# A change to a kernel

A Trainium2 kernel in raw Bass. Each change is traced through the code before it is run; then its result is given, and at the end why.

## The inputs

From the reference program:

~~~python
D_MODEL = 1024
BATCH = 1
SEQ = 128
DEPTH = 2
DEC_BATCH = 1
DEC_SEQ = 512
PAST_LEN = 128
GRID_W = 64
ROPE_BASE = 10000.0
NORM_EPS = 1e-6
NEG_INF = -1e30
QBLOCK = 128
N_BRANCH = 4
BRANCH_W = 256
RET_H = 4
RET_DK = 64
RET_DV = 64
RET_CHUNK = 128
WIN_HQ = 4
WIN_HKV = 2
WIN_HD = 64
WINDOW = 128
WIN_BLOCK = 128
DIFF_H = 4
DIFF_D = 32
DIFF_DV = 2 * DIFF_D
MLA_H = 4
MLA_NOPE = 64
MLA_ROPE = 32
MLA_V = 64
MLA_QRANK = 256
MLA_KVRANK = 128
D_FF = 2816
CONV_W = 3
IN_SPLITS = (RET_H * RET_DK, RET_H * RET_DK, RET_H * RET_DV, RET_H * RET_DV, WIN_HQ * WIN_HD, WIN_HKV * WIN_HD, WIN_HKV * WIN_HD, DIFF_H * 2 * DIFF_D, DIFF_H * 2 * DIFF_D, DIFF_H * DIFF_DV, MLA_QRANK, MLA_KVRANK, MLA_ROPE)
IN_WIDTH = sum(IN_SPLITS)
kernel_name = 'hybrid_diffusion_step'
~~~

The reference program's inputs, by name, type and shape:

~~~text
x_prompt: float32 [1, 128, 1024]
x_sample: float32 [1, 512, 1024]
state_ret: float32 [1, 2, 2, 4, 64, 64]
cache_win_k: float32 [1, 2, 128, 2, 64]
cache_win_v: float32 [1, 2, 128, 2, 64]
cache_diff_k: float32 [1, 2, 128, 4, 64]
cache_diff_v: float32 [1, 2, 128, 4, 64]
cache_mla_ckv: float32 [1, 2, 128, 128]
cache_mla_krope: float32 [1, 2, 128, 32]
c: float32 [1, 1024]
c_ctx: float32 [1024]
w_mod: float32 [2, 1024, 6144]
b_mod: float32 [2, 6144]
g_mix: float32 [2, 1024]
w_in: float32 [2, 1024, 2720]
ret_decay: float32 [2, 2, 4]
win_sink: float32 [2, 4]
diff_lambda: float32 [2, 4, 32]
g_diff: float32 [2, 64]
g_mla_q: float32 [2, 256]
w_mla_uq: float32 [2, 256, 384]
g_mla_kv: float32 [2, 128]
w_mla_ukv: float32 [2, 128, 512]
w_branch: float32 [2, 4, 256, 1024]
w_gate: float32 [2, 1024, 4096]
b_gate: float32 [2, 4096]
w_out: float32 [2, 1024, 1024]
g_ffn: float32 [2, 1024]
w_up: float32 [2, 1024, 5632]
b_up: float32 [2, 5632]
w_conv: float32 [2, 3, 5632]
b_conv: float32 [2, 5632]
w_down: float32 [2, 2816, 1024]
g_final: float32 [1024]
~~~

## The kernel

This version passes the check below. Parts that the changes do not touch are left out, as marked.

~~~python
import math
from contextlib import ExitStack
import numpy as np
import concourse.bass as bass
from concourse import mybir
F32 = mybir.dt.float32
F32R = mybir.dt.float32r
ACT = mybir.ActivationFunctionType
ALU = mybir.AluOpType
AX = mybir.AxisListType
P = 128
D = 1024
KD = D // P
DEPTH = 2
CTX = 128
LAT = 512
TOK = CTX + LAT
T = TOK // P
NL = LAT // P
HALF = TOK // 2
PAST = 128
KEYS = TOK + PAST
# ... lines 23 to 26 left out
FFT = D_FF // P
# ... lines 28 to 31 left out
BANK = 512
PADDED = TOK + 2
# ... lines 34 to 55 left out
    at, where = 0, {}
# ... lines 57 to 88 left out
MOD_ORDER = [i for p in range(4) for i in (p, p + 4)] + list(range(8, 24))
def weight_units():
    mod = iter(MOD_ORDER)
# ... lines 92 to 99 left out
    units += mods(2) + gate(3, 0) + mods(1) + gate(3, 1) + gate(3, 2) + gate(3, 3)
# ... lines 101 to 116 stand in the diff
    return 16 * sum(unit_loads(v) for v in range(u % RAW, u + 1, RAW))
# ... lines 118 to 126 left out
    n, at = br - 1, 8 + 5 * (br - 1)
    gate = lambda c: ("gate", 16 * n + c)
    branch = lambda c: ("branch", 16 * n + c)
    mod, row = (lambda k: ("mod", at + k)), (lambda k: ("mod_row", at + k))
# ... lines 131 to 156 left out
    return next(i for i, step in enumerate(FILL[br]) if ("gate", 16 * (br - 1) + 4 * mp + 3) in step)
# ... lines 158 to 172 left out
def build(nc, a, outs):
# ... lines 174 to 176 left out
    with ctx:
        slab = nc.alloc_sbuf_tensor("slab", [P, (nc.sbuf_usable_end - 1344) // 4], F32)
        top = [1536]
        def at(name, shape, dtype=F32, offset=None):
            size = int(np.prod(shape[1:])) * 4
            if offset is None:
                offset = top[0]
                top[0] += (size + 31) // 32 * 32
            assert offset + size <= nc.sbuf_usable_end - 64, (name, offset + size)
            return nc.alloc_sbuf_tensor_at(name, shape, dtype, offset=offset)
        x = at("x", [P, KD, TOK])
        h_hi, h_lo = at("h_hi", [P, KD, TOK], F32R), at("h_lo", [P, KD, TOK], F32R)
        raw = [at(f"raw{i}", [P, 2048]) for i in range(RAW)]
        w_hi = [at(f"w_hi{i}", [P, 2048], F32R) for i in range(WS)]
        w_lo = [at(f"w_lo{i}", [P, 2048], F32R) for i in range(WS)]
        const = at("const", [P, n_const])
        ones = at("ones", [P, P])
        vcol = at("vcol", [P, 317])
        cond = at("cond", [P, 16])
        cond_c = at("cond_c", [P, KD, 34])
        mod = at("mod", [P, 48, 2])
        scl = at("scl", [P, 2, KD, 2])
# ... lines 199 to 213 left out
        st5 = at("st5", [P, 4, 20])
        stat = at("stat", [P, 7, 8])
        eps_c = at("eps_c", [P, 1])
        token = at("token", [P, 1])
        BASE = (top[0] + 31) // 32 * 32
        Z0, Z1, TMP, PR, PTR, OR, FM, OTR = (BASE + b for b in (0, 10240, 20480, 26624, 36864, 41984, 47104, 69632))
        NT = BASE + 53760
# ... lines 221 to 256 left out
        rows = at("rows", [P, 4, P], offset=OTR + 17920)
        dlam = at("dlam", [P, 4, 32], offset=OTR + 19968)
        mod_row = at("mod_row", [P, 2, 256], offset=OTR + 17920)
        gs = at("gs", [P, 4, HALF], offset=TMP)
# ... lines 261 to 272 stand in the diff
        FB = BASE + 61632
# ... lines 274 to 280 left out
        crow = at("crow", [16, P], offset=BASE + 49152)
        def c(name, lo=0, hi=None):
            s, n = where[name]
            return const[:, s + lo:s + (n if hi is None else hi)]
        ident = c("ident")
        ps = ctx.enter_context(nc.psum_tensor("ps", [P, 8 * BANK], F32))
        def state_of(r, n):
            return state0[:, r] if n == (0, NL - 1)[r] else states[:, r, n]
        def bank(b, lo=0, hi=BANK):
# ... lines 290 to 299 stand in the diff
            return ap.rearrange("p (a n) -> p a n", a=2)
        BMOD, GMIX, GFFN, BGATE, BUP, BCONV, GDIFF, WCONV = 0, 48, 56, 64, 96, 140, 184, (185, 229, 273)
        class Signal:
# ... lines 303 to 313 stand in the diff
        mod_mm, (row_done, mod_t) = Signal("mod_product", 24), (Signal(n, 20) for n in ("mod_row_ready", "mod_transposed"))
        mod_done, scl_done = Signal("mod_ready", 20), Signal("scale_ready", 5)
        start_sq = Signal("start_squares")
# ... lines 317 to 323 stand in the diff
        g_mm, g_out = Signal("gate_chunk_product", 48), Signal("gate_chunk_ready", 48)
# ... lines 325 to 345 left out
        MLA_ITEMS = 4 + 1 + T + 2 + 4 + (T + 1) + 4
# ... lines 347 to 353 stand in the diff
# ... lines 354 to 357 left out
        vstep, vstart = Signal("vector_step"), Signal("vector_start")
        def counts(li):
            def now(sig, k):
                assert k > 0
                return li * sig.per + k
# ... lines 363 to 411 left out
        TAIL = 6 * BANK + 256
# ... lines 413 to 449 left out
        def unit_cols(u):
            _, k, n = unit_shape[u]
            return k * n
        unit_shape = [(kind,) + {"mod": (8, 256), "uq": (2, 384), "ukv": (1, 512), "gate": (8, 256),
                                 "out": (8, 256), "up": (8, 256), "in": (4, G_COLS[i[0]][1] if kind == "in" else 0),
                                 "down": (UP_GROUPS[i[0]][1] if kind == "down" else 0, 256)}[kind]
# ... lines 456 to 462 stand in the diff
                return low_ready(SPLITS.index(u))
# ... lines 464 to 466 left out
        def parts_released(s):
            kind, i, _ = UNITS[SPLITS[s]]
            if kind == "in":
                return (z_mm, T * (i[0] + 1)) if i[1] else (half_mm, i[0] + 1)
            if kind == "gate":
# ... lines 472 to 478 stand in the diff
                issuer.dma_start(dst, src).then_inc(rows_in.sem, 16)
# ... lines 480 to 492 left out
        def _(sp):
            def load_small(li):
# ... lines 495 to 509 left out
                for r in range(2):
# ... lines 511 to 519 stand in the diff
# ... lines 520 to 547 left out
            sp.wait_ge(y_out.sem, 16 * T)
        @block.gpsimd
        def _(pool):
            for li in range(DEPTH):
# ... lines 552 to 567 stand in the diff
                    pe.wait_ge(xin_done.sem, k - 2)
# ... lines 569 to 575 stand in the diff
                now = counts(li)
                def raw_unit(kind, i=0):
                    u = UNITS.index((kind, i, False))
                    pe.wait_ge(raw_loaded[u % RAW].sem, now(raw_loaded[u % RAW], loaded_count(u)))
                    _, k, n = unit_shape[u]
                    return raw[u % RAW][:, 0:k * n].rearrange("p (k n) -> p k n", k=k)
                def split_unit(kind, i):
                    u = UNITS.index((kind, i, True))
                    s = SPLITS.index(u)
# ... lines 585 to 591 stand in the diff
                            ins = mm(out, w_at(w_hl[wi]), at_(x_hl[xi]), start=first and q == 0, stop=final and q == 2)
                    return ins
                def mod_unit(i):
                    w = raw_unit("mod", i)
                    pe.wait_ge(row_done.sem, now(row_done, i - 4))
                    c0 = mod_col(i)
                    for k in range(KD):
                        q0 = 32 * (k % 4)
# ... lines 600 to 606 stand in the diff
                        w = raw_unit("mod", i)
                        for k in range(KD):
                            q0 = 32 * (k % 4)
                            last = mm(ps[q0:q0 + 32, c0:c0 + 256], cond_c[:, k, 2 - 2 * second:34 - 2 * second], w[:, k, :],
                                      start=second == 0 and k < 4, stop=second == 1 and k >= 4)
                        last.then_inc(mod_mm.sem, 1)
# ... lines 613 to 619 stand in the diff
                    pe.wait_ge(row_done.sem, now(row_done, i - 3))
                    pe.wait_ge(mod_done.sem, now(mod_done, i - 4))
# ... lines 622 to 630 left out
                def spread_rstd():
# ... lines 632 to 634 left out
                    last.then_inc(bc_mm.sem, 1)
# ... lines 636 to 642 stand in the diff
                    for q, t in enumerate(PART_TILES[part]):
                        last = mm(bank(6 + part, q * P, q * P + P), ones[:], diag[:, t, :], start=True, stop=True)
                    last.then_inc(bc_mm.sem, 1)
                def in_product(g, between=None, behind=()):
                    n, base = G_COLS[g][1], Z_BASE[g]
                    for half in range(2):
                        w_hl = split_unit("in", (g, half))
                        sweep = 4 if half == 0 else 2 if g == 0 else 0
                        steps = [(k4, t) for k4 in range(sweep) for t in range(T)] + [(k4, t) for t in range(T) for k4 in range(sweep, 4)]
                        for k4, t in steps:
                            k = 4 * half + k4
                            if g == 0 and t == 0:
                                pe.wait_ge(h_done.sem, now(h_done, k + 1))
                            b = (base + t) % 8
                            if k == 0 and g in (1, 4) and b < 2:
                                pe.wait_ge(z_done.sem, now(z_done, T * (g - 1) + b + 1))
                            if k == 0 and g == 5:
                                pe.wait_ge(z_done.sem, now(z_done, 3 * T + b + 1 if b < 5 else 4 * T + b - 4))
                            for q, (xi, wi) in enumerate(((0, 0), (0, 1), (1, 0))):
                                last = mm(bank(b, 0, n), (h_hi, h_lo)[xi][:, k, t * P:(t + 1) * P], w_hl[wi][:, k4, :],
                                          start=k == 0 and q == 0, stop=k == KD - 1 and q == 2)
                            if k == KD - 1:
# ... lines 665 to 672 stand in the diff
                                between(0)
# ... lines 674 to 713 left out
                def attention(br):
                    head0 = 4 * T * (br - 1)
                    for i in range(STEPS):
# ... lines 717 to 774 left out
                        for item in filling(br, i)[1:]:
# ... lines 776 to 794 stand in the diff
# ... lines 795 to 987 left out
                for q, (m, part) in enumerate(OUT_TILES):
                    if m % 2 == 0 and part != 1:
                        out_w[m // 2] = split_unit("out", m // 2)
                    if part is None:
                        b = 2 * (m % 2)
                        if m >= 2:
# ... lines 994 to 1005 stand in the diff
                        if m == 0:
# ... lines 1007 to 1017 stand in the diff
# ... lines 1018 to 1023 left out
                    for k in range(KD):
                        for part in range(2):
                            last = product3([bank(s4 + 2 * part, 0, HALF), bank(s4 + 2 * part + 1, 0, HALF)], w_hl,
                                            lambda w: w[:, k, part * P:(part + 1) * P], (h_hi[:, k], h_lo[:, k]), halves,
# ... lines 1028 to 1061 stand in the diff
                    b = 2 * (m % 4)
# ... lines 1063 to 1112 left out
        def _(sc):
            act_ = nc.scalar.activation
# ... lines 1115 to 1121 stand in the diff
                now = counts(li)
                one = slice(li, li + 1)
                nxt = [0]
                def round_unit():
                    s = nxt[0]
                    nxt[0] += 1
# ... lines 1128 to 1150 stand in the diff
                def take_row(i):
                    sc.wait_ge(mod_mm.sem, now(mod_mm, i + 1))
                    sc.wait_ge(mod_t.sem, now(mod_t, i - 5))
                    act_(mod_row[:, i % 2, :], ps[:, mod_col(i):mod_col(i) + 256], ACT.Copy).then_inc(row_done.sem, 1)
                def take_pair_row(p):
# ... lines 1156 to 1173 stand in the diff
                        sc.wait_ge(ss_mm.sem, counts(li - 1)(ss_mm, 3))
# ... lines 1175 to 1201 stand in the diff
                        sc.wait_ge(z_mm.sem, now(z_mm, T * g + t + 1))
                        dst = z5[:, t, :] if g == 5 else z[{1: 1, 4: 1}.get(g, 0)][:, t, :]
                        act_(dst, bank((b0 + t) % 8, 0, n), ACT.Copy).then_inc(z_done.sem, 1)
# ... lines 1205 to 1419 left out
                for m in range(2, KD):
# ... lines 1421 to 1423 left out
# ... lines 1424 to 1434 stand in the diff
                        sc.wait_ge(up_mm.sem, now(up_mm, j + 1))
# ... lines 1436 to 1438 left out
                        for part in range(2):
                            bias = vcol[:, BUP + FFT * part + j:BUP + FFT * part + j + 1]
                            u = u_pad[:, j % 2, part, :]
                            edge = CUT if j < 2 else HALF
# ... lines 1443 to 1449 stand in the diff
# ... lines 1450 to 1463 left out
        def _(ve):
# ... lines 1465 to 1475 left out
            tt(cond[:], cond[:], stat[:, 0:2, :].rearrange("p a b -> p (a b)"), ALU.mult).then_inc(cond_done.sem, 1)
            ve.wait_ge(cond_done.sem, 1)
            cond_k = cond[:].rearrange("p (w k) -> p k w", w=2)
            V.tensor_copy(cond_c[:, :, 2:4], cond_k).then_inc(cond_done.sem, 1)
# ... lines 1480 to 1489 stand in the diff
            for li in range(DEPTH):
                now = counts(li)
                def take_mod(i):
                    ve.wait_ge(mod_t.sem, now(mod_t, i - 3))
                    c0 = mod_t_col(i)
                    tt(mod[:, 2 * i:2 * i + 2, :], ps[:, c0:c0 + 4].rearrange("p (m w) -> p m w", m=2),
# ... lines 1496 to 1502 stand in the diff
                                 vcol[:, BMOD + 2 * i:BMOD + 2 * i + 2].unsqueeze(2).to_broadcast([P, 2, 2]), ALU.add)
                    ins.then_inc(mod_done.sem, 1)
                    ve.wait_ge(mod_done.sem, now(mod_done, p + 1))
                    scale(0, 2 * p, 2)
# ... lines 1507 to 1510 left out
                def rstd(done, t0, t1_):
                    n = t1_ - t0
                    ve.wait_ge(rms_done.sem, now(rms_done, done + 1))
                    V.reciprocal(st5[:, 1, t0:t1_], st5[:, 0, t0:t1_]).then_inc(vstep.sem, 1)
# ... lines 1515 to 1540 stand in the diff
# ... lines 1541 to 1566 left out
                def attention(br):
# ... lines 1568 to 1611 left out
                    for i in range(STEPS):
# ... lines 1613 to 1619 left out
                        for kind, q in filling(br, i):
                            if kind == "branch":
# ... lines 1622 to 1628 stand in the diff
                ve.wait_ge(small.sem, now(small, 16 * N_SMALL))
                for odd in range(2):
                    half_ = slice(64 * odd, 64 * odd + 64)
                    V.tensor_copy(decay[half_, 8:12], decay[half_, 0:8].rearrange("p (c e) -> p e c", e=2)[:, odd]).then_inc(vstep.sem, 1)
# ... lines 1633 to 1794 left out
                def take_out(m, part):
                    ve.wait_ge(out_mm.sem, now(out_mm, OUT_TILES.index((m, part)) + 1))
                    if part is None:
                        b = 2 * (m % 2)
                        pieces = ((0, 0, bank(b, 0, CTX)), (1, CTX, bank(b, CTX, HALF)), (1, HALF, bank(b + 1, 0, HALF)))
                    else:
                        b = OUT_BANK[m, part]
# ... lines 1802 to 1823 stand in the diff
                ins.then_inc(pads_done.sem, 1)
# ... lines 1825 to 1890 left out
~~~

## The check

Each version is built for the chip and then run in the instruction-level simulator with its race detector on. The run must end, and the outputs must be finite and agree with the reference within bounds. A version can fail by a data race, a semaphore race, a deadlock, NaN or inf, wrong values, a read of memory that it has not written, or a refusal by the build. The simulator fills memory that was never written with NaN and refuses most reads of bytes that still belong to an earlier tile.

## Change 1, to the kernel above

~~~diff
--- before.py
+++ after.py
@@ -101,16 +101,32 @@
     units += [("out", mp, True) for mp in range(4)]
     units += [(kind, i, True) for kind, i in MLP]
     return units
-OUT_TILES = [(m, None) for m in range(4)] + [(m, 0) for m in range(4, KD)] + [(m, 1) for m in range(4, KD)]
-OUT_BANK = {(4, 0): 4, (5, 0): 5, (6, 0): 0, (7, 0): 1, (4, 1): 2, (5, 1): 3, (6, 1): 0, (7, 1): 1}
+OUT_TILES = [(m, None) for m in range(5)] + [(m, 0) for m in range(5, KD)] + [(m, 1) for m in range(5, KD)]
+OUT_BANK = {(5, 0): 4, (6, 0): 5, (7, 0): 2, (5, 1): 3, (6, 1): 1, (7, 1): 5}
+OUT_BEHIND = {(7, 0): (3, None), (5, 1): (3, None), (6, 1): (4, None), (7, 1): (6, 0)}
 CUT = 2 * P
 PARTS = (slice(0, CUT), slice(CUT, TOK))
 PART_TILES = (range(0, 2), range(2, T))
+WHOLE = ((0, 0, CTX), (1, CTX, TOK))
+PIECES = (((0, 0, CTX), (1, CTX, CUT)), ((1, CUT, TOK),))
 UNITS = weight_units()
 N_UNITS = len(UNITS)
 N_SPLIT = sum(split for _, _, split in UNITS)
 RAW = 3
 WS = 2
+SPLIT_KEYS = [(kind, i) for kind, i, split in UNITS if split]
+LOW_BY_VECTOR = [("in", (0, 0)), ("in", (0, 1))]
+LOW_BY_POOL = [key for key in SPLIT_KEYS if key not in LOW_BY_VECTOR]
+def part_slots():
+    slots, n = [], 0
+    for key in SPLIT_KEYS:
+        if key == ("up", 0):
+            slots.append(WS)
+        else:
+            slots.append(n % WS)
+            n += 1
+    return slots
+SLOT = part_slots()
 def unit_loads(u):
     return 2 if UNITS[u][0] == "up" else 1
 def loaded_count(u):
@@ -261,12 +277,14 @@
         mix_hi = at("mix_hi", [P, KD, TOK], F32R, offset=BASE)
         mix_lo = at("mix_lo", [P, KD, TOK], F32R, offset=BASE + 20480)
         sig = at("sig", [P, 2, TOK], offset=BASE + 57344)
+        w_hi.append(at("w_hi_up", [P, 2048], F32R, offset=BASE + 40960))
+        w_lo.append(at("w_lo_up", [P, 2048], F32R, offset=BASE + 49152))
         acc = x
         x_saved = nc.dram_tensor("x_saved", [P, KD, TOK], F32).ap()
         sq = at("sq", [P, TOK], offset=BASE + 82272)
         ss = at("ss", [P, TOK], offset=BASE + 84832)
         t1 = at("t1", [P, 2, TOK], offset=NT + 5120)
-        hf = at("hf", [P, 2, TOK], offset=NT + 10240)
+        sq_b = at("sq_b", [P, 3, TOK - CUT], offset=NT + 10240)
         diag = at("diag", [P, T, P], offset=NT + 15360)
         a_hi = at("a_hi", [P, ACT_SLOTS, PADDED], F32R, offset=BASE)
         a_lo = at("a_lo", [P, ACT_SLOTS, PADDED], F32R, offset=BASE + 30816)
@@ -290,10 +308,12 @@
             return ps[:, b * BANK + lo:b * BANK + hi]
         def mod_col(i):
             return FILL_BANK[("mod", i)] * BANK
+        def x_ready(m, part):
+            return OUT_TILES.index((m, part)) + 1
         def mod_t_col(i):
             return FILL_BANK[("mod_row", i)] * BANK
-        def pair_col(p):
-            return (5 if p else 3) * BANK
+        def pair_col(li, p):
+            return 5 * BANK if p else 3 * BANK if li else 7 * BANK + P
         def tok2(b):
             return ps[:, b * BANK:(b + 2) * BANK].rearrange("p (a n) -> p a n", a=2)[:, :, 0:HALF]
         def two(ap):
@@ -303,11 +323,12 @@
             def __init__(self, name, per_layer=1):
                 self.sem, self.per = ctx.enter_context(nc.semaphore(name)), per_layer
         raw_loaded = [Signal(f"raw_loaded{i}", loaded_count(max(range(i, N_UNITS, RAW)))) for i in range(RAW)]
-        hi_done, lo_done = Signal("w_high_ready", N_SPLIT), Signal("w_low_ready", N_SPLIT)
+        hi_done, lo_done = Signal("w_high_ready", N_SPLIT), Signal("w_low_ready", len(LOW_BY_POOL))
+        lo_vec = Signal("w_low_by_vector", len(LOW_BY_VECTOR))
         half_mm = Signal("in_first_half", 6)
         N_ROWS, N_SMALL = 10, 15
         rows_in, small = Signal("rows_loaded", 16 * N_ROWS), Signal("small_loaded", 16 * N_SMALL)
-        start_loaded, made = Signal("start_loaded"), Signal("constants_made")
+        start_loaded, const_in, made = Signal("start_loaded"), Signal("const_loaded"), Signal("constants_made")
         cond_t, cond_raw, cond_sig, cond_done = (Signal(n) for n in ("cond_t", "cond_raw", "cond_sigmoid", "cond_ready"))
         xin_t, xin_done = Signal("x_transposed"), Signal("x_ready")
         vec_t, vec_done = Signal("vectors_transposed"), Signal("vectors_ready")
@@ -317,7 +338,8 @@
         ss_done = [Signal("squares_ready0"), Signal("squares_ready1", 2)]
         ss_mm = Signal("square_sums", 3)
         rms_done, diag_done, bc_mm = Signal("rms_ready", 3), Signal("rstd_diagonal", 3), Signal("rstd_spread", 3)
-        t1_done, hf_done, hh_done, h_done = (Signal(n, 24) for n in ("normed", "h_full", "h_high", "h_ready"))
+        t1_done, hh_done, h_done = (Signal(n, 24) for n in ("normed", "h_high", "h_ready"))
+        sqb_done = Signal("part_squares", 3)
         z_mm, z_done = Signal("in_product", 6 * T), Signal("z_ready", 6 * T)
         branch_loaded = Signal("branch_loaded", 16 * NB)
         x_stored, x_loaded = Signal("x_stored", 16), Signal("x_loaded", 16 * KD)
@@ -347,7 +369,7 @@
         mla_mm, mla_done = Signal("mla_product", MLA_ITEMS), Signal("mla_ready", MLA_ITEMS)
         gate_mm, br_mm, gate_sig, gate_read = (Signal(n, 8) for n in ("gate_product", "branch_product", "gate_tanh", "gate_read"))
         mix_acc, mix_h, mix_done = Signal("mixed_sum", 8), Signal("mixed_high", 8), Signal("mixed_ready", 8)
-        out_mm, x_out = Signal("out_product", 12), Signal("x_after_mixers", 12)
+        out_mm, x_out = Signal("out_product", len(OUT_TILES)), Signal("x_after_mixers", len(OUT_TILES))
         pads_done = Signal("pads_zeroed")
         up_mm, up_done = Signal("up_product", FFT), Signal("up_ready", FFT)
         cv_done, sg_done, af_done = Signal("conv_ready", FFT), Signal("mlp_sigmoid", FFT), Signal("mlp_product", FFT)
@@ -456,7 +478,10 @@
                       for kind, i, _ in UNITS]
         SPLITS = [u for u, unit in enumerate(UNITS) if unit[2]]
         def low_ready(s):
-            return lo_done, s + 1
+            key = SPLIT_KEYS[s]
+            return (lo_vec, LOW_BY_VECTOR.index(key) + 1) if key in LOW_BY_VECTOR else (lo_done, LOW_BY_POOL.index(key) + 1)
+        def slot_before(s):
+            return next((q for q in range(s - 1, -1, -1) if SLOT[q] == SLOT[s]), None)
         def raw_released(u):
             kind, i, split = UNITS[u]
             if split:
@@ -472,7 +497,7 @@
                 return (g_mm, 16 * i[0] + 4 * i[1] + 4) if i[0] < 3 else (gate_mm, 2 * i[1] + 2)
             if kind == "down":
                 return down_mm, 8 * i[0] + 2 * i[1] + 2
-            return (out_mm, (2, 4, 10, 12)[i]) if kind == "out" else (up_mm, i + 1)
+            return (out_mm, (2, 4, 9, 11)[i]) if kind == "out" else (up_mm, i + 1)
         def load_rows(issuer, li):
             one = slice(li, li + 1)
             def load(dst, src):
@@ -511,9 +536,9 @@
                     for j in range(2):
                         load(state0[:, r, j, :], a["state_ret"][0, one, r, 2 * j:2 * j + 2].rearrange("l e d v -> (l e d) v"))
                 assert loads[0] == N_SMALL, loads
-            sp.dma_start(const[:], a["const"]).then_inc(start_loaded.sem, 16)
-            sp.dma_start(crow[0:8, :], a["c_ctx"].rearrange("(k p) -> k p", p=P)).then_inc(start_loaded.sem, 16)
-            sp.dma_start(crow[8:16, :], a["c"].rearrange("b (k p) -> (b k) p", p=P)).then_inc(start_loaded.sem, 16)
+            sp.dma_start(const[:], a["const"]).then_inc(const_in.sem, 16)
+            sp.dma_start(crow[0:8, :], a["c_ctx"].rearrange("(k p) -> k p", p=P)).then_inc(const_in.sem, 16)
+            sp.dma_start(crow[8:16, :], a["c"].rearrange("b (k p) -> (b k) p", p=P)).then_inc(const_in.sem, 16)
             sp.dma_start(x_tm[:, 0:1, :], a["x_prompt"].rearrange("b p d -> p b d")).then_inc(start_loaded.sem, 16)
             sp.dma_start(x_tm[:, 1:T, :], a["x_sample"].rearrange("b (t p) d -> p (b t) d", p=P)).then_inc(start_loaded.sem, 16)
             for li in range(DEPTH):
@@ -552,16 +577,25 @@
                 now = counts(li)
                 for s, u in enumerate(SPLITS):
                     n = unit_cols(u)
+                    if SPLIT_KEYS[s] in LOW_BY_VECTOR:
+                        continue
                     pool.wait_ge(hi_done.sem, now(hi_done, s + 1))
                     for c0 in range(0, n, 512):
                         c1 = min(n, c0 + 512)
-                        ins = nc.gpsimd.tensor_tensor(w_lo[s % WS][:, c0:c1], raw[u % RAW][:, c0:c1], w_hi[s % WS][:, c0:c1].bitcast(F32), ALU.subtract)
+                        ins = nc.gpsimd.tensor_tensor(w_lo[SLOT[s]][:, c0:c1], raw[u % RAW][:, c0:c1], w_hi[SLOT[s]][:, c0:c1].bitcast(F32), ALU.subtract)
                     ins.then_inc(lo_done.sem, 1)
         @block.tensor
         def _(pe):
             mm, tr = nc.tensor.matmul, nc.tensor.transpose
-            pe.wait_ge(start_loaded.sem, 80)
+            pe.wait_ge(const_in.sem, 48)
             tr(bank(7, 0, 16), crow[:, :], ident[0:16, 0:16]).then_inc(cond_t.sem, 1)
+            def turn_vectors(b):
+                for s, (n, c0) in enumerate(((96, 0), (89, 96), (88, 185), (44, 273))):
+                    last = tr(bank(b, c0, c0 + n), rows[0:n, s, :], ident[0:n, 0:n])
+                last.then_inc(vec_t.sem, 1)
+            pe.wait_ge(rows_in.sem, 16 * N_ROWS)
+            turn_vectors(6)
+            pe.wait_ge(start_loaded.sem, 32)
             for k in range(KD):
                 b = 2 * (k % 3)
                 if k >= 3:
@@ -569,7 +603,6 @@
                 for t in range(T):
                     last = tr(bank(b, t * P, t * P + P), x_tm[:, t, k * P:(k + 1) * P], ident)
                 last.then_inc(xin_t.sem, 1)
-            pe.wait_ge(xin_done.sem, KD)
             pe.wait_ge(cond_done.sem, 2)
             pe.wait_ge(made.sem, 4)
             for li in range(DEPTH):
@@ -585,7 +618,7 @@
                     sig, count = low_ready(s)
                     pe.wait_ge(sig.sem, now(sig, count))
                     _, k, n = unit_shape[u]
-                    return [w[s % WS][:, 0:k * n].rearrange("p (k n) -> p k n", k=k) for w in (w_hi, w_lo)]
+                    return [w[SLOT[s]][:, 0:k * n].rearrange("p (k n) -> p k n", k=k) for w in (w_hi, w_lo)]
                 def product3(outs2, w_hl, w_at, x_hl, x_at, first, final):
                     for q, (wi, xi) in enumerate(((0, 0), (0, 1), (1, 0))):
                         for out, at_ in zip(outs2, x_at):
@@ -600,7 +633,7 @@
                         last = mm(ps[q0:q0 + 32, c0:c0 + 256], cond_c[:, k, 2:34], w[:, k, :], start=k < 4, stop=k >= 4)
                     last.then_inc(mod_mm.sem, 1)
                 def mod_pair(p):
-                    c0 = pair_col(p)
+                    c0 = pair_col(li, p)
                     if p >= 2:
                         pe.wait_ge(mod_done.sem, now(mod_done, p))
                     for second, i in enumerate((p, p + 4)):
@@ -613,7 +646,7 @@
                 def fold_pair(p):
                     pe.wait_ge(row_done.sem, now(row_done, p + 1))
                     for m in range(2):
-                        c0 = pair_col(p) + 256 + 4 * m
+                        c0 = pair_col(li, p) + 256 + 4 * m
                         last = mm(ps[:, c0:c0 + 4], mod_row[:, p % 2, m * P:(m + 1) * P], c("fold"), start=True, stop=True)
                     last.then_inc(mod_t.sem, 1)
                 def mod_transpose(i):
@@ -636,7 +669,7 @@
                 def part_sums(part):
                     pe.wait_ge(ss_done[1].sem, now(ss_done[1], part + 1))
                     for t in PART_TILES[part]:
-                        last = mm(bank(4 + part, t, t + 1), ss[:, t * P:(t + 1) * P], ones[:, 0:1], start=True, stop=True)
+                        last = mm(bank(6 + part, 400 + t, 401 + t), ss[:, t * P:(t + 1) * P], ones[:, 0:1], start=True, stop=True)
                     last.then_inc(ss_mm.sem, 1)
                 def spread_part(part):
                     pe.wait_ge(diag_done.sem, now(diag_done, part + 2))
@@ -665,8 +698,8 @@
                                 last.then_inc(z_mm.sem, 1)
                                 if between and t < 2:
                                     between(1 + t)
-                            if t == T - 1 and k < len(behind):
-                                behind[k]()
+                            if (k, t) in behind:
+                                behind[k, t]()
                         if half == 0:
                             last.then_inc(half_mm.sem, 1)
                             if between:
@@ -776,19 +809,25 @@
                             fill(item)
                 if li:
                     pe.wait_ge(x_down.sem, counts(li - 1)(x_down, 22))
-                pe.wait_ge(rows_in.sem, now(rows_in, 16 * N_ROWS))
-                for s, (n, c0) in enumerate(((96, 0), (89, 96), (88, 185), (44, 273))):
-                    last = tr(bank(0, c0, c0 + n), rows[0:n, s, :], ident[0:n, 0:n])
-                last.then_inc(vec_t.sem, 1)
+                    pe.wait_ge(rows_in.sem, now(rows_in, 16 * N_ROWS))
+                    turn_vectors(0)
                 mod_pair(0)
                 if li:
                     pe.wait_ge(x_down.sem, counts(li - 1)(x_down, 24))
                     token_sums()
                 fold_pair(0)
+                pe.wait_ge(mod_done.sem, now(mod_done, 1))
                 spread_rstd()
-                mod_pair(1)
+                if li:
+                    mod_pair(1)
                 pe.wait_ge(vec_done.sem, now(vec_done, 1))
-                in_product(0, behind=[lambda: fold_pair(1), lambda: mod_pair(2), lambda: fold_pair(2), lambda: mod_pair(3), lambda: fold_pair(3)])
+                pe.wait_ge(xin_done.sem, KD)
+                behind = {(1, 4): lambda: mod_pair(2), (2, 1): lambda: fold_pair(2), (3, 4): lambda: mod_pair(3), (4, 1): lambda: fold_pair(3)}
+                if li:
+                    behind[0, 1] = lambda: fold_pair(1)
+                else:
+                    behind[0, 4], behind[1, 1] = lambda: mod_pair(1), lambda: fold_pair(1)
+                in_product(0, behind=behind)
                 in_product(1)
                 pe.wait_ge(z_done.sem, now(z_done, T + 3))
                 fill(("gate", 0))
@@ -994,12 +1033,8 @@
                             pe.wait_ge(x_out.sem, now(x_out, m - 1))
                         to, at_ = [bank(b, 0, HALF), bank(b + 1, 0, HALF)], halves
                     else:
-                        if (m, part) in ((6, 0), (7, 0)):
-                            pe.wait_ge(x_out.sem, now(x_out, 3))
-                        if (m, part) in ((4, 1), (5, 1)):
-                            pe.wait_ge(x_out.sem, now(x_out, 4))
-                        if (m, part) in ((6, 1), (7, 1)):
-                            pe.wait_ge(x_out.sem, now(x_out, m + 1))
+                        if (m, part) in OUT_BEHIND:
+                            pe.wait_ge(x_out.sem, now(x_out, x_ready(*OUT_BEHIND[m, part])))
                         cols = PARTS[part]
                         to, at_ = [bank(OUT_BANK[m, part], 0, cols.stop - cols.start)], [lambda ap: ap[:, cols]]
                     for k in range(KD):
@@ -1007,11 +1042,11 @@
                             pe.wait_ge(mix_done.sem, now(mix_done, k + 1))
                         last = product3(to, out_w[m // 2], lambda w: w[:, k, m % 2 * P:(m % 2 + 1) * P],
                                         (mix_hi[:, k], mix_lo[:, k]), at_, k == 0, k == KD - 1)
+                        if (m, part, k) == (5, 1, 4):
+                            part_sums(0)
+                        if (m, part, k) == (6, 1, 0):
+                            spread_part(0)
                     last.then_inc(out_mm.sem, 1)
-                    if (m, part) == (4, 1):
-                        part_sums(0)
-                    if (m, part) == (5, 1):
-                        spread_part(0)
                 wide = [lambda ap: ap[:, 0:322], lambda ap: ap[:, 322:PADDED]]
                 def up_tile(j):
                     w_hl = split_unit("up", j)
@@ -1028,34 +1063,25 @@
                                             k == 0, k == KD - 1)
                     last.then_inc(up_mm.sem, 1)
                 def first_up(j, tokens):
-                    u = UNITS.index(("up", j, True))
-                    q_ = SPLITS.index(u)
-                    hi, lo = (w[q_ % WS][:].rearrange("p (k n) -> p k n", k=KD) for w in (w_hi, w_lo))
+                    w_hl = split_unit("up", j)
                     cols = PARTS[tokens]
-                    at_ = lambda part: bank(4 * j + 2 * part + tokens, 0, cols.stop - cols.start)
-                    if tokens == 0:
-                        pe.wait_ge(hi_done.sem, now(hi_done, q_ + 1))
-                        pe.wait_ge(h_done.sem, now(h_done, 16)) if j else pe.wait_ge(x_out.sem, now(x_out, 11))
-                        for q, (w, h) in enumerate(((hi, h_hi), (hi, h_lo), (lo, h_hi))):
-                            if q == 2:
-                                pe.wait_ge(lo_done.sem, now(lo_done, q_ + 1))
-                            for k in range(KD):
-                                if j == 0 and q == 0:
-                                    pe.wait_ge(h_done.sem, now(h_done, 8 + k + 1))
-                                for part in range(2):
-                                    mm(at_(part), w[:, k, part * P:(part + 1) * P], h[:, k, cols], start=q == 0 and k == 0, stop=q == 2 and k == KD - 1)
-                            if j == 0 and q == 0:
-                                part_sums(1)
-                            if j == 0 and q == 1:
-                                spread_part(1)
+                    if j == 0:
+                        pe.wait_ge(x_out.sem, now(x_out, x_ready(6, 1) if tokens else x_ready(7, 0)))
                     else:
-                        pe.wait_ge(h_done.sem, now(h_done, 24)) if j else pe.wait_ge(x_out.sem, now(x_out, 12))
-                        for k in range(KD):
-                            if j == 0:
-                                pe.wait_ge(h_done.sem, now(h_done, 16 + k + 1))
-                            for part in range(2):
-                                last = product3([at_(part)], (hi, lo), lambda w: w[:, k, part * P:(part + 1) * P], (h_hi[:, k], h_lo[:, k]),
-                                                [lambda ap: ap[:, cols]], k == 0, k == KD - 1)
+                        pe.wait_ge(h_done.sem, now(h_done, 24 if tokens else 16))
+                        if tokens:
+                            pe.wait_ge(x_out.sem, now(x_out, x_ready(7, 1)))
+                    for k in range(KD):
+                        if j == 0:
+                            pe.wait_ge(h_done.sem, now(h_done, 8 + 8 * tokens + k + 1))
+                        for part in range(2):
+                            last = product3([bank(4 * j + 2 * part + tokens, 0, cols.stop - cols.start)], w_hl, lambda w: w[:, k, part * P:(part + 1) * P],
+                                            (h_hi[:, k], h_lo[:, k]), [lambda ap: ap[:, cols]], k == 0, k == KD - 1)
+                        if (j, tokens, k) == (1, 0, 2):
+                            part_sums(1)
+                        if (j, tokens, k) == (1, 0, 5):
+                            spread_part(1)
+                    if tokens:
                         last.then_inc(up_mm.sem, 1)
                 def down_part(g, m, ks):
                     j0, nj = UP_GROUPS[g]
@@ -1115,7 +1141,8 @@
             load_rows(sc, 0)
             sc.wait_ge(cond_raw.sem, 1)
             act_(stat[:, 0:2, :].rearrange("p a b -> p (a b)"), cond[:], ACT.Sigmoid).then_inc(cond_sig.sem, 1)
-            sc.wait_ge(start_loaded.sem, 80)
+            sc.wait_ge(start_loaded.sem, 32)
+            sc.wait_ge(made.sem, 4)
             for t in range(T):
                 act_(y_tm[:, t, :], x_tm[:, t, :], ACT.Square, accum_out=st5[:, 2, t:t + 1]).then_inc(start_sq.sem, 1)
             for li in range(DEPTH):
@@ -1128,23 +1155,23 @@
                     u = SPLITS[s]
                     n = unit_cols(u)
                     sc.wait_ge(raw_loaded[u % RAW].sem, now(raw_loaded[u % RAW], loaded_count(u)))
-                    if s >= WS:
-                        sig, count = parts_released(s - WS)
+                    if slot_before(s) is not None:
+                        sig, count = parts_released(slot_before(s))
                         sc.wait_ge(sig.sem, now(sig, count))
                     elif li:
-                        sig, count = parts_released(max(range(s, N_SPLIT, WS)))
+                        sig, count = parts_released(max(q for q in range(N_SPLIT) if SLOT[q] == SLOT[s]))
                         sc.wait_ge(sig.sem, counts(li - 1)(sig, count))
-                    act_(w_hi[s % WS][:, 0:n], raw[u % RAW][:, 0:n], ACT.Copy).then_inc(hi_done.sem, 1)
+                    act_(w_hi[SLOT[s]][:, 0:n], raw[u % RAW][:, 0:n], ACT.Copy).then_inc(hi_done.sem, 1)
                 def round_quarter(q):
                     s = nxt[0]
                     u = SPLITS[s]
                     n = unit_cols(u) // 4
                     if q == 0:
                         sc.wait_ge(raw_loaded[u % RAW].sem, now(raw_loaded[u % RAW], loaded_count(u)))
-                        if s >= WS:
-                            sig, count = parts_released(s - WS)
+                        if slot_before(s) is not None:
+                            sig, count = parts_released(slot_before(s))
                             sc.wait_ge(sig.sem, now(sig, count))
-                    ins = act_(w_hi[s % WS][:, q * n:(q + 1) * n], raw[u % RAW][:, q * n:(q + 1) * n], ACT.Copy)
+                    ins = act_(w_hi[SLOT[s]][:, q * n:(q + 1) * n], raw[u % RAW][:, q * n:(q + 1) * n], ACT.Copy)
                     if q == 3:
                         ins.then_inc(hi_done.sem, 1)
                         nxt[0] += 1
@@ -1156,18 +1183,13 @@
                     sc.wait_ge(mod_mm.sem, now(mod_mm, 2 * p + 2))
                     if p >= 2:
                         sc.wait_ge(mod_t.sem, now(mod_t, p - 1))
-                    act_(mod_row[:, p % 2, :], ps[:, pair_col(p):pair_col(p) + 256], ACT.Copy).then_inc(row_done.sem, 1)
-                def norm_step(k, done, cols, pieces):
+                    act_(mod_row[:, p % 2, :], ps[:, pair_col(li, p):pair_col(li, p) + 256], ACT.Copy).then_inc(row_done.sem, 1)
+                def norm_step(k, done, pieces):
                     sc.wait_ge(t1_done.sem, now(t1_done, done + k + 1))
-                    if k >= 2:
-                        sc.wait_ge(h_done.sem, now(h_done, done + k - 1))
                     i = 1 if done else 0
                     for w, c0, c1 in pieces:
-                        ins = act_(hf[:, k % 2, c0:c1], t1[:, k % 2, c0:c1], ACT.Identity, bias=mod[:, 24 * i + k, w:w + 1],
-                                   scale=scl[:, i, k, w:w + 1])
-                    ins.then_inc(hf_done.sem, 1)
-                    sc.wait_ge(hf_done.sem, now(hf_done, done + k + 1))
-                    act_(h_hi[:, k, cols], hf[:, k % 2, cols], ACT.Copy).then_inc(hh_done.sem, 1)
+                        ins = act_(h_hi[:, k, c0:c1], t1[:, k % 2, c0:c1], ACT.Identity, bias=mod[:, 24 * i + k, w:w + 1])
+                    ins.then_inc(hh_done.sem, 1)
                 def mixer_norm():
                     if li:
                         take_pair_row(0)
@@ -1175,27 +1197,23 @@
                         act_(st5[:, 0, 0:T], bank(4, 0, T), ACT.Sqrt, bias=eps_c[:], scale=1.0 / D).then_inc(rms_done.sem, 1)
                     else:
                         sc.wait_ge(start_sq.sem, T)
-                        sc.wait_ge(made.sem, 4)
                         act_(st5[:, 0, 0:T], st5[:, 2, 0:T], ACT.Sqrt, bias=eps_c[:], scale=1.0 / D).then_inc(rms_done.sem, 1)
                         take_pair_row(0)
                     round_unit()
                     for k in range(KD):
-                        if k % 2 == 0:
-                            sc.wait_ge(scl_done.sem, now(scl_done, k // 2 + 1))
-                        norm_step(k, 0, slice(0, TOK), ((0, 0, CTX), (1, CTX, TOK)))
-                        if k in (0, 2, 4):
-                            take_pair_row(k // 2 + 1)
+                        norm_step(k, 0, WHOLE)
+                        if k in (1, 3, 5):
+                            take_pair_row((k + 1) // 2)
                         if k == 3:
                             round_unit()
                 def part_norm(part):
                     ts_ = PART_TILES[part]
                     sc.wait_ge(ss_mm.sem, 3 * li + part + 1)
-                    act_(st5[:, 0, ts_.start:ts_.stop], bank(4 + part, ts_.start, ts_.stop), ACT.Sqrt, bias=eps_c[:], scale=1.0 / D).then_inc(rms_done.sem, 1)
+                    act_(st5[:, 0, ts_.start:ts_.stop], bank(6 + part, 400 + ts_.start, 400 + ts_.stop), ACT.Sqrt, bias=eps_c[:], scale=1.0 / D).then_inc(rms_done.sem, 1)
                     if part == 0:
                         round_unit()
-                        sc.wait_ge(scl_done.sem, now(scl_done, 5))
                     for k in range(KD):
-                        norm_step(k, 8 + 8 * part, PARTS[part], ((1, CUT, TOK),) if part else ((0, 0, CTX), (1, CTX, CUT)))
+                        norm_step(k, 8 + 8 * part, PIECES[part])
                 def take_z(g, tiles=range(T)):
                     n, b0 = G_COLS[g][1], Z_BASE[g]
                     for t in tiles:
@@ -1424,11 +1442,14 @@
                     mix_high(m)
                     load_x(m - 1)
                 load_x(KD - 1)
-                for mp in range(2):
+                for mp in range(3):
                     round_unit()
                 part_norm(0)
+                for m in range(5, KD):
+                    sc.wait_ge(x_out.sem, now(x_out, x_ready(m, 1)))
+                    act_(sq_b[:, m - 5, :], x[:, m, CUT:TOK], ACT.Square).then_inc(sqb_done.sem, 1)
+                part_norm(1)
                 round_unit()
-                part_norm(1)
                 sc.wait_ge(pads_done.sem, now(pads_done, 1))
                 for kind, j in MLP:
                     if kind == "up":
@@ -1443,7 +1464,7 @@
                             for d0, b, c0, n in ((1, 0, 0, CTX), (2 + CTX, 0, CTX, edge - CTX), (2 + edge, 1, 0, TOK - edge)):
                                 ins = act_(u[:, d0:d0 + n], bank(s4 + 2 * part + b, c0, c0 + n), ACT.Identity, bias=bias)
                         ins.then_inc(up_done.sem, 1)
-                    if nxt[0] < N_SPLIT:
+                    if nxt[0] < N_SPLIT and (kind, j) != ("up", 0):
                         round_unit()
                     if kind == "up":
                         sc.wait_ge(cv_done.sem, now(cv_done, j + 1))
@@ -1480,10 +1501,11 @@
             step = Steps()
             def take_vectors(li):
                 ve.wait_ge(vec_t.sem, counts(li)(vec_t, 1))
-                V.tensor_copy(vcol[:], bank(0, 0, 317)).then_inc(vec_done.sem, 1)
+                V.tensor_copy(vcol[:], bank(0 if li else 6, 0, 317)).then_inc(vec_done.sem, 1)
                 ve.wait_ge(vec_done.sem, counts(li)(vec_done, 1))
                 ts(vcol[:, BGATE:BGATE + 32], vcol[:, BGATE:BGATE + 32], 0.5, None, ALU.mult).then_inc(vstep.sem, 1)
                 ve.wait_ge(vstep.sem, step())
+            take_vectors(0)
             for k in range(KD):
                 ve.wait_ge(xin_t.sem, k + 1)
                 V.tensor_copy(x[:, k, :], bank(2 * (k % 3), 0, TOK)).then_inc(xin_done.sem, 1)
@@ -1496,7 +1518,7 @@
                        vcol[:, BMOD + 2 * i:BMOD + 2 * i + 2].unsqueeze(2).to_broadcast([P, 2, 2]), ALU.add).then_inc(mod_done.sem, 1)
                 def take_pair(p):
                     ve.wait_ge(mod_t.sem, now(mod_t, p + 1))
-                    c0 = pair_col(p) + 256
+                    c0 = pair_col(li, p) + 256
                     for second in range(2):
                         i = p + 4 * second
                         ins = tt(mod[:, 2 * i:2 * i + 2, :], ps[:, c0:c0 + 8].rearrange("p (m w) -> p m w", m=2)[:, :, 2 * second:2 * second + 2],
@@ -1515,26 +1537,52 @@
                     ve.wait_ge(vstep.sem, step())
                     tt(diag[:, t0:t1_, :], ident.unsqueeze(1).to_broadcast([P, n, P]), st5[:, 1, t0:t1_].unsqueeze(2).to_broadcast([P, n, P]), ALU.mult)\
                         .then_inc(diag_done.sem, 1)
-                def norm_step(k, done, cols, spread):
-                    if k < KD:
-                        if k >= 2:
-                            ve.wait_ge(hf_done.sem, now(hf_done, done + k - 1))
-                        tt(t1[:, k % 2, cols], x[:, k, cols], spread, ALU.mult).then_inc(t1_done.sem, 1)
-                    if k:
-                        q = k - 1
-                        ve.wait_ge(hh_done.sem, now(hh_done, done + q + 1))
-                        tt(h_lo[:, q, cols], hf[:, q % 2, cols], h_hi[:, q, cols].bitcast(F32), ALU.subtract).then_inc(h_done.sem, 1)
+                def scaled(k, done, pieces, spread, c_at):
+                    i = 1 if done else 0
+                    if k >= 2:
+                        ve.wait_ge(h_done.sem, now(h_done, done + k - 1))
+                    for w, c0, c1 in pieces:
+                        ins = stt(t1[:, k % 2, c0:c1], x[:, k, c0:c1], scl[:, i, k, w:w + 1], bank(spread, c0 - c_at, c1 - c_at), ALU.mult, ALU.mult)
+                    ins.then_inc(t1_done.sem, 1)
+                def low_of(k, done, pieces):
+                    ve.wait_ge(hh_done.sem, now(hh_done, done + k + 1))
+                    i = 1 if done else 0
+                    for w, c0, c1 in pieces:
+                        ins = stt(h_lo[:, k, c0:c1], t1[:, k % 2, c0:c1], mod[:, 24 * i + k, w:w + 1], h_hi[:, k, c0:c1].bitcast(F32), ALU.add, ALU.subtract)
+                    ins.then_inc(h_done.sem, 1)
+                def low_weights(key):
+                    s = SPLIT_KEYS.index(key)
+                    u = SPLITS[s]
+                    n = unit_cols(u)
+                    ve.wait_ge(hi_done.sem, now(hi_done, s + 1))
+                    tt(w_lo[SLOT[s]][:, 0:n], raw[u % RAW][:, 0:n], w_hi[SLOT[s]][:, 0:n].bitcast(F32), ALU.subtract).then_inc(lo_vec.sem, 1)
                 def mixer_norm():
                     ve.wait_ge(bc_mm.sem, now(bc_mm, 1))
+                    ve.wait_ge(scl_done.sem, now(scl_done, 1))
+                    scaled(0, 0, WHOLE, 6, 0)
+                    scaled(1, 0, WHOLE, 6, 0)
+                    low_weights(("in", (0, 0)))
+                    low_of(0, 0, WHOLE)
+                    for k in range(2, KD + 1):
+                        if k % 2:
+                            scaled(k, 0, WHOLE, 6, 0)
+                            low_of(k - 1, 0, WHOLE)
+                        else:
+                            low_of(k - 1, 0, WHOLE)
+                            if k < KD:
+                                take_pair(k // 2)
+                                ve.wait_ge(scl_done.sem, now(scl_done, k // 2 + 1))
+                                scaled(k, 0, WHOLE, 6, 0)
+                        if k == 4:
+                            low_weights(("in", (0, 1)))
+                def part_norm(part):
+                    ve.wait_ge(bc_mm.sem, now(bc_mm, part + 2))
+                    done, at_ = 8 + 8 * part, CUT * part
                     for k in range(KD + 1):
-                        norm_step(k, 0, slice(0, TOK), bank(6, 0, TOK))
-                        if k in (1, 3, 5):
-                            take_pair((k + 1) // 2)
-                def part_norm(part, ks):
-                    if 0 in ks:
-                        ve.wait_ge(bc_mm.sem, now(bc_mm, part + 2))
-                    for k in ks:
-                        norm_step(k, 8 + 8 * part, PARTS[part], bank(6 + part, 0, PARTS[part].stop - PARTS[part].start))
+                        if k < KD:
+                            scaled(k, done, PIECES[part], 6 + part, at_)
+                        if k:
+                            low_of(k - 1, done, PIECES[part])
                 def rope(zv, n, w, cos, sin, tmp, ready):
                     cosv = cos.rearrange("p (t c) -> p t c", t=NL)
                     sinv = sin.rearrange("p (t c) -> p t c", t=NL)
@@ -1622,7 +1670,8 @@
                                 take_branch(q)
                             if kind == "mod_row":
                                 take_mod(q)
-                take_vectors(li)
+                if li:
+                    take_vectors(li)
                 rstd(0, 0, T)
                 take_pair(0)
                 mixer_norm()
@@ -1802,22 +1851,31 @@
                         pieces = ((1, CUT, bank(b, 0, TOK - CUT)),) if part else ((0, 0, bank(b, 0, CTX)), (1, CTX, bank(b, CTX, CUT)))
                     add_to_x(m, 16, pieces).then_inc(x_out.sem, 1)
                     ve.wait_ge(x_out.sem, now(x_out, OUT_TILES.index((m, part)) + 1))
+                    if part == 1:
+                        return
                     ins = add_square(m, slice(0, TOK) if part is None else PARTS[part])
                     if m == KD - 1:
                         ins.then_inc(ss_done[1].sem, 1)
                     elif m:
                         ins.then_inc(vstep.sem, 1)
                         ve.wait_ge(vstep.sem, step())
-                for m, part in OUT_TILES[:9]:
+                for m, part in OUT_TILES[:8]:
                     take_out(m, part)
                 rstd(1, 0, 2)
-                take_out(5, 1)
-                part_norm(0, range(3))
-                take_out(6, 1)
-                part_norm(0, range(3, KD + 1))
-                take_out(7, 1)
+                ve.wait_ge(scl_done.sem, now(scl_done, 5))
+                part_norm(0)
+                for m, part in OUT_TILES[8:]:
+                    take_out(m, part)
+                for m in range(5, KD):
+                    ve.wait_ge(sqb_done.sem, now(sqb_done, m - 4))
+                    ins = tt(ss[:, PARTS[1]], ss[:, PARTS[1]], sq_b[:, m - 5, :], ALU.add)
+                    if m == KD - 1:
+                        ins.then_inc(ss_done[1].sem, 1)
+                    else:
+                        ins.then_inc(vstep.sem, 1)
+                        ve.wait_ge(vstep.sem, step())
                 rstd(2, 2, T)
-                part_norm(1, range(KD + 1))
+                part_norm(1)
                 ve.wait_ge(h_done.sem, now(h_done, 24))
                 for col, n in ((0, 1), (1 + CTX, 1), (UB - 2, 2)):
                     ins = V.memset(u_pad[:, :, :, col:col + n], 0.0)
~~~

### Trace

**Step 1, hunks in order.**
- OUT_TILES 12 to 11; new banks and OUT_BEHIND; SLOT gives ("up", 0) slot 2; two low halves go to the vector engine.
- w_hi_up/w_lo_up at BASE+40960/49152; hf becomes sq_b at NT+10240.
- pair_col by layer: bank 7+128 for layer 0 pair 0. New semaphores lo_vec, const_in, sqb_done; hf_done goes.
- low_ready, slot_before, out release counts (2, 4, 9, 11).
- SP loads split over const_in and start_loaded; pool skips two units.
- PE: vectors turned early into bank 6, xin_done wait moved, sums in bank 6/7 at column 400, behind keyed by (k, t), first_up rewritten.
- Scalar: SLOT rounding, h_hi straight from t1, part squares in sq_b, three rounds.
- Vector: scaled/low_of, low_weights, late squares.

**Step 2, start.** Three loads add 48 to const_in, two add 32 to start_loaded; each wait takes the full sum. Could a left-out line still wait for start_loaded 80? The two printed waits are changed; others are not visible. `turn_vectors(6)` needs rows_in 160, issued by `load_rows(sc, 0)` before any scalar wait. mod_row has the same bytes as rows (OTR+17920, 2048 B). Its first write waits mod_mm 2, a matmul after the transposes on PE; the Trainium skill's TensorE page says matmuls complete in program order. Closed.

**Step 3, bank 6 and bank 7 in layer 0.** vcol is copied from bank 6 before the x copies, and spread_rstd waits for diag_done, later on the same vector stream after a vec_done wait. Pair 0 takes bank 7 columns 128..383, its fold 384..391. cond_t used columns 0..15; `pe.wait_ge(cond_done.sem, 2)` precedes mod_pair. spread_rstd then writes bank 6 and bank 7 columns 0..127. Could it hit take_pair(0) reading bank 7? `pe.wait_ge(mod_done.sem, now(mod_done, 1))` stands in front. The x transposes stay in banks 0..5.

**Step 4, moved xin_done wait.** Is x[k] read by the vector engine without its copy being waited for? PE waits xin_done up to 5 in the x loop, so bc_mm orders x[0..4]. scaled(2) onward follows take_pair(1), which waits mod_t 2. In layer 0 that comes from fold_pair(1) at (1, 1), after `pe.wait_ge(xin_done.sem, KD)`. Thus x[5..7] are ordered too. mod_pair(1) in bank 5 sits at (0, 4), also after it.

**Step 5, mixer_norm cycle, layer 0.** Vector: scaled 0, scaled 1 (t1_done 2), low weights (hi_done 1), low_of(0) gives h_done 1. PE runs k=0 and at (0, 4) mod_pair(1), mod_mm 4. Scalar after norm_step(1), so hh_done 2, takes row 1. Vector low_of(1) gives h_done 2 before take_pair(1); PE reaches (1, 1), fold, mod_t 2. At (1, 4) mod_pair(2) needs mod_done 2, now available.

Middle: row 2 at scalar k=3 needs t1_done 4 and mod_mm 6, both reached; fold at (2, 1) needs h_done 3 from low_of(2). Vector k=4 does low_of(3), take_pair(2), scaled(4), then low weights needing hi_done 2, rounded after row 2.

Last: mod_pair(3) at (3, 4), half 1 needs lo_vec 2, h_done 5 from low_of(4), fold at (4, 1) needs row 4 from scalar k=5. is met in time: half 1 sweeps 2, so (4, 1) is visited before h_done 6 is waited for. Layer 1 folds pair 1 at (0, 1), with row 2 taken after t1_done 2. No cycle here. The raw-ring order of the first units lies in left-out lines, so that part stays open.

**Step 6, scaled and low_of.** t1[k%2] is rewritten after h_done k-1, and low_of waited hh_done, so both readers are through. Scalar lost its scl_done wait; t1_done follows the vector's scl_done wait, and scale follows mod_done, so mod bias is ordered. `(x*scl)*rstd`, then `t1+bias`, then `(t1+bias)-h_hi` is the same quantity. One PSUM input per instruction meets the PSUM page's limit.

**Step 7, out tiles.** m=4 uses banks 0 and 1 after x_out 3. (5,0) takes 4, (6,0) takes 5, (7,0) takes 2 after x_out 4, (5,1) takes 3 after 4, (6,1) takes 1 after 5, (7,1) takes 5 after 7. Every bank is read before reuse. out unit 2 serves tiles index 4, 5, 8, so release 9; unit 3 serves 6, 7, 9, 10, so 11. Counts agree.

**Step 8, norm parts.** ss_done 1 comes from (7,0), before (5,1) on PE. part_sums(0) writes bank 6 columns 400, 401; scalar reads, diag, spread_part(0) after (6,1) k=0 in bank 1. Scalar rounds up 1 and waits out_mm 9, which PE reaches first. Does a start flag clear an open group? The PSUM page makes it bank × quadrant; the open groups are in banks 3 and 1, and later 4 and 6 against sums in bank 7. Columns 400..404 miss the spread's 0..383.

After part_norm(0), vector takes the last three tiles, scalar squares into sq_b (4608 B, BASE+64000..68608; t1 ends at 64000), and vector adds with vstep waits, then ss_done 2.

**Step 9, first_up.** (0,0) banks 0, 2 after x_out 8; (1,0) banks 4, 6 after h_done 16, when the rstd in bank 6 is read; (0,1) banks 1, 3 after x_out 10; (1,1) banks 5, 7 after h_done 24 and x_out 11. part_sums(1) now sits in (1,0). Tokens inner would hang (0,1) on h_done 17. The call order is left out; the old (1,0) wait of only h_done 16 and the old x_out 11, then 12, fit tokens outer.

**Step 10, slot 2.** Scalar rounds out 2, out 3, up 0, then up 1 into out 2's slot, then up 2 into out 3's. The MLP loop skips one round at up 0; at up 1, up_mm 2 is already met, so slot 0's successor is free. In layer 1 up 0 waits layer 0's up_mm 1. w_hi_up overlaps a_lo slots 3 to 10 (30816+2568·j); those products follow up_mm 4, after up 0's reads. Before the write, scalar has passed every mix_high, hence all gate and branch products. DMA readers and temporaries at those offsets are in left-out lines.

**Step 11, weighing.** No printed line gives a fault. The riskiest new access is the slot-2 weight area over mixer scratch, closed by the round following mix_high for all m; bank 7 in layer 0 closes by the mod_done 1 wait. The forecast is a pass, with doubt over unseen tenants, unit order and call order.

Verdict before the run: it passes the check (chance of passing: 73 in 100).

### Result

The version passed the check. It also gave the right result on a Trainium2 chip.

## Why change 1 passed

A near version failed with a data race:

~~~text
RaceCondition: Single-core race (core 0)
WRITE(t1_141) without proper synchronization with prior op READ(t1_141) which is DVE instruction #787, but this WRITE is only synchronized with DVE instructions through #784.
Prior Instruction I-21848 : DVE TensorScalarPtr wait:S[h_high]>=9 out=[dt.float32r@h_lo_51_set:[[5120, 128], [1, 128]]] in=[dt.float32@t1_141_set:[[1280, 128], [1, 128]], dt.float32@mod_64_set+48:[[96, 128], [1, 1]], dt.float32@h_hi_50_set:[[5120, 128], [1, 128]]] op0=AluOpType.add reverse0=False op1=AluOpType.subtract reverse1=False apply_transpose=False is_tensor_scalar_addr=False is_scalar_tensor_tensor=True is_tensor_tensor_scan=False negate_second_output=False 
[cut]
~~~

From that version to this one:

~~~diff
--- before.py
+++ after.py
@@ -1540,4 +1540,6 @@
                 def scaled(k, done, pieces, spread, c_at):
                     i = 1 if done else 0
+                    if k >= 2:
+                        ve.wait_ge(h_done.sem, now(h_done, done + k - 1))
                     for w, c0, c1 in pieces:
                         ins = stt(t1[:, k % 2, c0:c1], x[:, k, c0:c1], scl[:, i, k, w:w + 1], bank(spread, c0 - c_at, c1 - c_at), ALU.mult, ALU.mult)
~~~

The easiest place to break was the two-slot buffer `t1`. Before the change the vector engine only wrote it, and `h_lo` was computed from `hf`. Now `low_of` also reads `t1[:, k % 2, c0:c1]` on the vector engine, and `scaled(k)` overwrites the same slot two trips later.

In `part_norm` the issue order is scaled 0, scaled 1, low_of 0, scaled 2. `scaled(2)` therefore writes slot 0 directly behind its last reader. The line that keeps this right is `ve.wait_ge(h_done.sem, now(h_done, done + k - 1))`; for done = 8 and k = 2 it waits for 9, the increment of `low_of(0)`.

The near version lacked that wait. Its message names the read, DVE #787, with `wait:S[h_high]>=9` and `mod_64_set+48`: `low_of(0)` of part 0, first piece. The write is not printed in full; it is likely `scaled(2)`, ordered only through #784.

`mixer_norm` has the same reuse, but its even trips wait on `mod_done` and `scl_done` from later vector instructions, which cover the earlier reads.

The deciding rule comes from the message: issue order on the vector engine does not order a write after an earlier read. The Trainium skill's VectorE page measures stale data between two instructions of that engine only for read after write; whether this write-after-read would harm a chip is not shown.

The trace in hindsight. The forecast was right. Step 6 decided it: "t1[k%2] is rewritten after h_done k-1" is exactly the line that the near version lacked. It did not say that this wait is needed within one engine, and step 11 put the slot-2 weight area first instead. 

One detail in step 10 is false: "w_hi_up overlaps a_lo slots 3 to 10". w_hi_up, 40960 to 49152, meets slots 3 to 7; only together with w_lo_up do they reach slot 10. The order argument is unaffected. 

Step 5 left the raw ring open, step 9 the `first_up` call order, step 10 other tenants of those bytes, all on left-out lines; the pass shows no failure from them in this run.

To carry over. When a change makes an engine read a rotating buffer that it also writes, check that each rewrite waits on the semaphore of that engine's own last read, in every loop that shares the helper, since other waits may cover it in only one of them.
